# A change to a kernel

A Trainium2 kernel in raw Bass for eight cores. Each change is traced through the code before it is run; then its result is given, and at the end why.

## The inputs

From the reference program:

~~~python
D_MODEL = 1024
BATCH = 8
SEQ = 2048
DEPTH = 2
D_MIX = D_MODEL
GROUP_W = D_MIX // 4
CHUNK = 128
GM_HEADS = 4
GM_HEAD_DIM = GROUP_W // GM_HEADS
SSM_D_INNER = GROUP_W
SSM_HEAD_DIM = 64
SSM_HEADS = SSM_D_INNER // SSM_HEAD_DIM
SSM_GROUPS = 2
SSM_D_STATE = 128
SSM_CONV_K = 4
SSM_CONV_DIM = SSM_D_INNER + 2 * SSM_GROUPS * SSM_D_STATE
SSM_CHUNK = CHUNK
POOL_WINDOWS = (2, 4, 8, 16)
POOL_GROUPS = len(POOL_WINDOWS)
POOL_GROUP_DIM = GROUP_W // POOL_GROUPS
DA_HEADS = 4
DA_V_DIM = GROUP_W // DA_HEADS
DA_QK_DIM = DA_V_DIM // 2
Q_BLOCK = 128
D_FF = -(-8 * D_MODEL // (3 * 256)) * 256
GM_IN = 2 * GROUP_W
SSM_IN = SSM_D_INNER + SSM_CONV_DIM + SSM_HEADS
POOL_IN = GROUP_W
DA_IN = 3 * GROUP_W
D_IN = GM_IN + SSM_IN + POOL_IN + DA_IN
IN_SPLITS = (GM_IN, GM_IN + SSM_IN, GM_IN + SSM_IN + POOL_IN)
RMS_EPS = 1e-6
kernel_name = 'hybrid_parallel_heads_gmlp_ssd_pool_diffattn'
def setup_inputs(seed: int = 0) -> dict:
    key = jax.random.key(seed)
    ks = jax.random.split(key, 32)
    f32 = jnp.float32
    nrm = lambda k, shape, s: jax.random.normal(k, shape, f32) * s
    dt0 = jnp.exp(jax.random.uniform(ks[7], (DEPTH, SSM_HEADS), f32, math.log(1e-3), math.log(1e-1)))
    return {
        'x': jax.random.normal(ks[0], (BATCH, SEQ, D_MODEL), f32),
        'norm1_w': 1.0 + nrm(ks[1], (DEPTH, D_MODEL), 0.05),
        'w_in': nrm(ks[2], (DEPTH, D_MODEL, D_IN), D_MODEL ** -0.5),
        'gm_norm_w': 1.0 + nrm(ks[3], (DEPTH, GM_HEADS, GM_HEAD_DIM), 0.05),
        'gm_ws': nrm(ks[4], (DEPTH, GM_HEADS, CHUNK, CHUNK), CHUNK ** -0.5),
        'gm_bs': 1.0 + nrm(ks[5], (DEPTH, GM_HEADS, CHUNK), 0.05),
        'ssm_conv_w': nrm(ks[6], (DEPTH, SSM_CONV_DIM, SSM_CONV_K), SSM_CONV_K ** -0.5),
        'ssm_conv_b': nrm(ks[8], (DEPTH, SSM_CONV_DIM), 0.02),
        'ssm_dt_bias': dt0 + jnp.log(-jnp.expm1(-dt0)),
        'ssm_a_log': jnp.log(jax.random.uniform(ks[9], (DEPTH, SSM_HEADS), f32, 1.0, 16.0)),
        'ssm_d': 1.0 + nrm(ks[10], (DEPTH, SSM_HEADS), 0.1),
        'ssm_norm_w': 1.0 + nrm(ks[11], (DEPTH, SSM_D_INNER), 0.05),
        'pool_w': nrm(ks[12], (DEPTH, POOL_GROUPS, POOL_GROUP_DIM, POOL_GROUP_DIM), POOL_GROUP_DIM ** -0.5),
        'pool_scale': 1.0 + nrm(ks[13], (DEPTH, GROUP_W), 0.1),
        'da_q_norm_w': 1.0 + nrm(ks[14], (DEPTH, DA_QK_DIM), 0.05),
        'da_k_norm_w': 1.0 + nrm(ks[15], (DEPTH, DA_QK_DIM), 0.05),
        'da_lambda_q1': nrm(ks[16], (DEPTH, DA_QK_DIM), 0.1),
        'da_lambda_k1': nrm(ks[17], (DEPTH, DA_QK_DIM), 0.1),
        'da_lambda_q2': nrm(ks[18], (DEPTH, DA_QK_DIM), 0.1),
        'da_lambda_k2': nrm(ks[19], (DEPTH, DA_QK_DIM), 0.1),
        'da_subln_w': 1.0 + nrm(ks[20], (DEPTH, DA_V_DIM), 0.05),
        'w_out': nrm(ks[21], (DEPTH, D_MIX, D_MODEL), D_MIX ** -0.5),
        'norm2_w': 1.0 + nrm(ks[22], (DEPTH, D_MODEL), 0.05),
        'ffn_w_gate': nrm(ks[23], (DEPTH, D_MODEL, D_FF), D_MODEL ** -0.5),
        'ffn_w_up': nrm(ks[24], (DEPTH, D_MODEL, D_FF), D_MODEL ** -0.5),
        'ffn_w_down': nrm(ks[25], (DEPTH, D_FF, D_MODEL), D_FF ** -0.5),
    }
~~~

## The kernel

This version passes the check below. Parts that the changes do not touch are left out, as marked.

~~~python
import math
from contextlib import ExitStack
import numpy as np
import concourse.bass as bass
import concourse.mybir as mybir
from concourse.bass_utils import run_bass_kernel_spmd
F32 = mybir.dt.float32
BF16 = mybir.dt.bfloat16
U8 = mybir.dt.uint8
AF = mybir.ActivationFunctionType
ALU = mybir.AluOpType
AX = mybir.AxisListType
PSUM_NAME = 'ps'
def _esize(dt):
    if dt == F32:
        return 4
    if dt == BF16:
        return 2
    if dt == U8:
        return 1
    raise ValueError(str(dt))
def boxes(ap):
# ... lines 23 to 61 left out
    def __init__(self, no, n, banks):
        self.no, self.n, self.banks, self.bank = no, n, banks, None
    def view(self):
        v = LazyAP(self, ())
        return v[:, 0, :] if self.n == 1 else v
class LazyAP:
    def __init__(self, tile, steps):
        self.tile, self.steps = tile, steps
    def __getitem__(self, idx):
        return LazyAP(self.tile, self.steps + (lambda a: a[idx],))
    def bitcast(self, dt):
        return LazyAP(self.tile, self.steps + (lambda a: a.bitcast(dt),))
    def rearrange(self, pat, **kw):
        return LazyAP(self.tile, self.steps + (lambda a: a.rearrange(pat, **kw),))
    def unsqueeze(self, d):
        return LazyAP(self.tile, self.steps + (lambda a: a.unsqueeze(d),))
    def to_broadcast(self, shape):
        return LazyAP(self.tile, self.steps + (lambda a: a.to_broadcast(shape),))
    def at(self, ps, bank):
        a = ps[:, bank:bank + self.tile.n, :]
        for f in self.steps:
            a = f(a)
        return a
class Psum:
    ap = None
def real(x):
    return x.at(Psum.ap, x.tile.bank) if isinstance(x, LazyAP) else x
def width(ap):
    if isinstance(ap, LazyAP):
        ap = ap.at(Psum.ap, 0)
    n = 1
    for st, cnt in ap.ap[1:]:
        n *= cnt
    return n
def solid(ap):
    if isinstance(ap, (tuple, LazyAP)):
        return True
    es = _esize(ap.dtype)
    dims = [(abs(st), cnt) for st, cnt in list(ap.ap)[1:] if cnt > 1 and st != 0]
    n = es
    for st, cnt in dims:
        n *= cnt
    return n == sum(b[4] - b[3] for b in boxes(ap)) or ap.tensor.name == PSUM_NAME
def carve(lst, plo, phi, lo, hi):
    out = []
    for r in lst:
        if plo <= r[0] and r[1] <= phi and lo < r[3] and r[2] < hi:
            if r[2] < lo:
                out.append(r[:3] + (lo,) + r[4:])
            if hi < r[3]:
                out.append(r[:2] + (hi,) + r[3:])
        else:
            out.append(r)
    return out
class Op:
    def __init__(self, eng, thunk, rds, wrs, dur, tab=None, key=None, lat=0.0, guards=()):
        self.eng, self.thunk, self.dur, self.tab, self.key, self.lat = eng, thunk, dur, tab, key, lat
        self.ards, self.awrs = rds, wrs
        self.rds = [b for a in rds for b in boxes(a)]
        self.wrs = [b for a in wrs for b in boxes(a)]
        self.full = all(solid(a) for a in wrs)
        self.grd = [b for a in guards for b in boxes(a)]
        self.tiles = [a.tile for a in list(rds) + list(wrs) if isinstance(a, LazyAP)]
    def place(self):
        if self.tiles:
            self.rds = [b for a in self.ards for b in boxes(real(a))]
            self.wrs = [b for a in self.awrs for b in boxes(real(a))]
class Prog:
    ENGS = ('pe', 'act', 'dve', 'pool', 'sp')
    def __init__(self, nc, sem_alloc):
        self.nc = nc
        self.sem_alloc = sem_alloc
        self.atoms = []
        self.open = None
        self.bias = 0.0
        self.prio = []
        self.semh = {}
        self.ntile = 0
        self.guards = ()
        for e in ('pe', 'act', 'dve', 'pool'):
            self.semh['c_' + e] = sem_alloc('c_' + e)
    def tile(self, banks, n=1):
        self.ntile += 1
        return Tile(self.ntile, n, banks).view()
    def begin(self):
        self.open = []
    def end(self):
        self.atoms.append(self.open)
        self.prio.append(self.bias)
        self.open = None
    def add(self, op):
        if self.open is not None:
            assert not self.open or self.open[0].eng == op.eng
            self.open.append(op)
        else:
            self.atoms.append([op])
            self.prio.append(self.bias)
    def op(self, eng, thunk, rds=(), wrs=(), dur=0.2, tab=None):
        rds = [r for r in rds if r is not None and not isinstance(r, (int, float))]
        self.add(Op(eng, thunk, rds, list(wrs), dur, tab, guards=self.guards))
        self.guards = ()
    def dma(self, queue, out, in_, key, rds=(), wrs=(), kb=64.0):
        dur = 0.95 if queue == 'pool' else 0.1
        self.add(Op(queue, lambda e: e.dma_start(out=out, in_=in_), list(rds), list(wrs), dur, None, 'd_' + key, kb))
# ... lines 166 to 192 left out
    LAT = {('pe', 'pe'): 0.0, ('pe', 'act'): 0.26, ('pe', 'dve'): 0.26}
    def lat(self, a, b):
        if a == b:
            return 0.0 if a == 'pe' else 0.06
        return self.LAT.get((a, b), 0.12)
    def schedule(self):
# ... lines 199 to 237 left out
        TABS = {'exp': (0, 6), 'tanh': (0, 18), 'ln': (6,), 'silu': (18,)}
# ... lines 239 to 385 left out
    def resolve(self, eng, need):
        waits = []
        own = 'c_' + eng
        K = self.K[eng]
# ... lines 390 to 404 left out
    def emit(self, block):
        semh = self.semh
        plan = self.plan
        def run(engname, e):
            for waits, thunk, tok in plan[engname]:
                alone = list(waits) if thunk is None else list(waits[:-1])
                for k in range(0, len(alone), 2):
                    w_ins = e.wait_ge(semh[alone[k][0]], alone[k][1])
                    if k + 1 < len(alone):
                        w_ins._wait_ge(semh[alone[k + 1][0]], alone[k + 1][1])
                if thunk is None:
                    continue
                ins = thunk(e)
                if waits:
                    s, v = waits[-1]
                    ins._wait_ge(semh[s], v)
                ins.then_inc(semh[tok[0]], 16 if tok[0].startswith('d_') else 1)
        @block.tensor
        def _(e):
            run('pe', e)
        @block.scalar
        def _(e):
            run('act', e)
        @block.vector
        def _(e):
            run('dve', e)
        @block.gpsimd
        def _(e):
            run('pool', e)
        @block.sync
        def _(e):
            run('sp', e)
    def mm(self, out, lhsT, rhs, start=True, stop=True, dur=None):
        n = width(rhs)
        d = max(n, 64) / 2400.0 + 0.003
        if rhs.dtype == F32:
            d *= 4
        self.op('pe', lambda e: e.matmul(real(out), lhsT, rhs, start=start, stop=stop), [lhsT, rhs], [out],
                d if dur is None else dur)
    def transpose(self, out, in_, ident):
        self.op('pe', lambda e: e.transpose(real(out), in_, ident), [in_, ident], [out], 0.06)
    TAB = {AF.Exp: 'exp', AF.Ln: 'ln', AF.Tanh: 'tanh', AF.Silu: 'silu'}
    def act(self, out, in_, func, bias=None, scale=None):
        kw = {}
        rd = [in_]
        d = 0.175 + width(in_) * 0.000833
        if bias is not None:
            kw['bias'] = bias
            rd.append(bias)
        if scale is not None:
            kw['scale'] = scale
            rd.append(scale)
        d += 0.093 * sum(not isinstance(r, (int, float)) for r in rd[1:])
        self.op('act', lambda e: e.activation(out, real(in_), func, **kw), rd, [out], d, self.TAB.get(func))
    def vdur(self, eng, n):
        if eng == 'pool':
            return 0.1 + n * 0.0021
        return 0.165 + n / 960.0
    def tt(self, eng, out, in0, in1, op):
        d = 1.0 if op == ALU.pow else self.vdur(eng, width(out))
        self.op(eng, lambda e: e.tensor_tensor(out, real(in0), real(in1), op), [in0, in1], [out], d)
    def ts(self, eng, out, in0, s1, s2=None, op0=ALU.mult, op1=None):
        kw = {}
        if op1 is not None:
            kw['op1'] = op1
        self.op(eng, lambda e: e.tensor_scalar(out, real(in0), s1, s2, op0, **kw), [in0, s1, s2], [out],
                self.vdur(eng, width(out)))
    def stt(self, out, in0, scalar, in1, op0, op1):
        self.op('dve', lambda e: e.scalar_tensor_tensor(out, real(in0), scalar, real(in1), op0, op1), [in0, scalar, in1], [out],
                0.06 + self.vdur('dve', width(out)))
    def copy(self, eng, out, in_):
        if eng == 'act':
            self.op(eng, lambda e: e.copy(out, real(in_)), [in_], [out], 0.175 + width(out) * 0.000833)
        else:
            self.op(eng, lambda e: e.tensor_copy(out, real(in_)), [in_], [out], self.vdur(eng, width(out)))
    def memset(self, eng, out, val):
        self.op(eng, lambda e: e.memset(out, val), [], [out], 0.1 + width(out) * 0.001)
    def recip(self, out, in_):
        self.op('dve', lambda e: e.reciprocal(out, real(in_)), [in_], [out], 0.165 + width(in_) / 960.0)
    def rsum(self, out, in_):
        self.op('dve', lambda e: e.reduce_sum(out, in_, AX.X), [in_], [out], 0.155 + width(in_) / 960.0)
D = 1024
L = 2048
NT = 16
NS = 4
DIN = 2564
DFF = 2816
NJ = DFF // 128
EPS = 1e-6
SM_SCALE = 32 ** -0.5
SLOPES = [2.0 ** (-8.0 * (h + 1) / 4) for h in range(4)]
POOL_WINDOWS = (2, 4, 8, 16)
NEGV = -30000.0
GELU_C = 0.7978845608028654
CP_N1W, CP_N2W, CP_CONVW, CP_DCOL, CP_SSMNW, CP_PSCALE, CP_QNW, CP_KNW, CP_SUBLN = 0, 8, 16, 40, 42, 44, 46, 47, 48
NCOLP = 49
RP_GMNW, RP_DTB, RP_ALOG, RP_LQ1, RP_LK1, RP_LQ2, RP_LK2 = 0, 256, 260, 264, 296, 328, 360
NROWP = 392
CF_U, CF_SL, CF_ALIBI, CF_INVWIN, CF_INVC16, CF_M6, CF_M4 = 0, 128, 256, 324, 326, 358, 360
NCF = 362
CB_IDENT, CB_U, CB_NEG, CB_BD32, CB_BD64, CB_HEAD, CB_CB, CB_SEL = 0, 128, 256, 384, 512, 640, 644, 650
NCB = 682
def make_consts():
    cf = np.zeros((128, NCF), np.float32)
    cb = np.zeros((128, NCB), np.float32)
    j = np.arange(128)[:, None]
    l = np.arange(128)[None, :]
    cf[:, CF_U:CF_U + 128] = (j <= l)
    cf[:, CF_SL:CF_SL + 128] = (j > l)
    for h in range(4):
        for e in range(17):
            cf[:, CF_ALIBI + h * 17 + e] = SLOPES[h] * (np.arange(128) - 128.0 * e)
    for c in range(2):
        for p in range(128):
            win = POOL_WINDOWS[2 * c + p // 64]
            cf[p, CF_INVWIN + c] = 1.0 / win
            for t in range(16):
                cf[p, CF_INVC16 + c * 16 + t] = 1.0 / min(t + 1, win)
    cf[0:6, CF_M6] = 1.0
    cf[6:12, CF_M6 + 1] = 1.0
    cf[0:4, CF_M4] = 1.0
    cf[4:8, CF_M4 + 1] = 1.0
    cb[:, CB_IDENT:CB_IDENT + 128] = np.eye(128)
    cb[:, CB_U:CB_U + 128] = (j <= l)
    cb[:, CB_NEG:CB_NEG + 128] = np.where(j <= l, 0.0, NEGV)
    cb[:, CB_BD32:CB_BD32 + 128] = (j // 32 == l // 32)
    cb[:, CB_BD64:CB_BD64 + 128] = (j // 64 == l // 64)
    for p in range(8):
        cb[p, CB_HEAD + p % 4] = 1.0
    for p in range(12):
        cb[p, CB_CB + p % 6] = 1.0
    for p in range(96):
        cb[p, CB_SEL + p % 32] = 1.0
    return cf, cb
class Bump:
    def __init__(self, buf, base, limit):
        self.buf, self.off, self.limit = buf, base, limit
    def alloc(self, shape, dt):
        n = 1
        for s in shape:
            n *= s
        nb = n * _esize(dt)
        off = (self.off + 31) // 32 * 32
        assert off + nb <= self.limit, (off, nb, self.limit)
        self.off = off + nb
        v = self.buf[:, off:off + nb].bitcast(dt)
        if len(shape) == 2:
            v = v.rearrange("p (a b) -> p a b", a=shape[0])
        elif len(shape) == 3:
            v = v.rearrange("p (a b c) -> p a b c", a=shape[0], b=shape[1])
        return v
KB = 1024
TMP_BYTES = 3 * KB
NRING = 5
NACT = 5
NSG = 2
def build(nlayers=2):
    nc = bass.Bass("TRN2", target_bir_lowering=False)
    def din(name, shape):
        return nc.dram_tensor(name, list(shape), F32, kind="ExternalInput").ap()
    x_d = din("xT", [D, L])
    w_in_d = din("w_in", [2, D, DIN])
    w_out_d = din("w_out", [2, D, D])
    wg_d = din("ffn_w_gate", [2, D, DFF])
    wu_d = din("ffn_w_up", [2, D, DFF])
    wd_d = din("ffn_w_down", [2, DFF, D])
    wsT_d = din("gm_wsT", [2, 4, 128, 128])
    gbs_d = din("gm_bs", [2, 4, 128])
    cvb_d = din("ssm_conv_b", [2, 6, 128])
    poolw_d = din("pool_w", [2, 4, 64, 64])
    colp_d = din("colp", [2, 128, NCOLP])
    rowp_d = din("rowp", [2, 1, NROWP])
    cf_d = din("cf", [128, NCF])
    cb_d = din("cb", [128, NCB])
    out_d = nc.dram_tensor("out", [D, L], F32, kind="ExternalOutput").ap()
    xs_d = nc.dram_tensor("xspill", [D, L], F32, kind="Internal").ap()
    rows8 = lambda ap: ap.rearrange("(c p) t -> p c t", p=128)
    x_rows, out_rows, xs_rows = rows8(x_d), rows8(out_d), rows8(xs_d)
    es = ExitStack()
    def sb(name, shape, dt):
        return es.enter_context(nc.sbuf_tensor("s_" + name, list(shape), dt))
    P = Prog(nc, lambda name: es.enter_context(nc.semaphore(name)))
    xr = sb("x", [128, 64 * KB], U8)
    hT = sb("hT", [128, 2, 2, 8, 512], BF16)
    hb = hT[:].rearrange("p h s c t -> p (h s c t)").bitcast(U8)
    mt = sb("mix", [128, 16 * KB], U8)
    rg = sb("ring", [128, NRING * 8 * KB], U8)
    wx = sb("wx", [128, 8 * KB], U8)
    tp = sb("tmp", [128, TMP_BYTES], U8)
    kT = sb("k", [128, 2, L], BF16)
    vb = sb("v", [128, NT, 4, 66], BF16)
    ptx = sb("pt", [128, 2, 512], BF16)
    rsm = sb("rsm", [128, 2, 8], F32)
    ssb = sb("ssb", [128, 2, 8], F32)
    actr = sb("act", [128, NACT, 512], BF16)
    sgr = sb("sg", [128, NSG, 512], F32)
    sgb = sgr[:].rearrange("p a b -> p (a b)").bitcast(U8)
    actb = actr[:].rearrange("p a b -> p (a b)").bitcast(U8)
    xT = xr[:].bitcast(F32).rearrange("p (s c t) -> p s c t", s=NS, c=8)
    mixT = mt[:].bitcast(BF16).rearrange("p (s c t) -> p s c t", s=2, c=8)
    cF = sb("cF", [128, NCF], F32)
    cB = sb("cB", [128, NCB], BF16)
    onesb = sb("onesb", [128, 128], BF16)
    colp = sb("colp", [128, NCOLP], F32)
    rowp = sb("rowp", [128, NROWP], F32)
    small = sb("small", [128, 32], F32)
    cvb = sb("cvb", [12, 128], BF16)
    gbs = sb("gbs", [8, 128], BF16)
    wsTm = sb("wsTm", [128, 4, 128], BF16)
    wdt = sb("wdt", [128, 8, 4], BF16)
    dtp = sb("dtp", [128, 6, 32], F32)
    atm3 = tp[:, 1024:1024 + 384].bitcast(F32)
    R3 = sb("R3", [128, 128], BF16)
    hist = sb("hist", [128, 2, 16], F32)
    carry = sb("carry", [128, 6, 4], BF16)
    wbd = sb("wbd", [128, 2, 128], BF16)
    dws = sb("dws", [128, 6, 4, 128], BF16)
    Sst = sb("Sst", [128, 256], F32)
    Sbf = sb("Sbf", [128, 256], BF16)
    Psum.ap = es.enter_context(nc.psum_tensor(PSUM_NAME, [128, 8, 512], F32))
    identb = cB[:, CB_IDENT:CB_IDENT + 128]
    Ub = cB[:, CB_U:CB_U + 128]
    NEGb = cB[:, CB_NEG:CB_NEG + 128]
    bd32b = cB[:, CB_BD32:CB_BD32 + 128]
    bd64b = cB[:, CB_BD64:CB_BD64 + 128]
    Uf = cF[:, CF_U:CF_U + 128]
    SLf = cF[:, CF_SL:CF_SL + 128]
    neghalf = small[:, 31:32]
    lo64, hi64 = slice(0, 64), slice(64, 128)
    h4 = lambda ap: ap.rearrange("p (h d) -> p h d", h=4)
    g22 = lambda ap: ap.rearrange("p (g r l) -> p g r l", g=2, r=2)
    def view(buf, off, shape, dt):
        return Bump(buf, off, off + 64 * KB).alloc(shape, dt)
    def load_w(dst, src, key):
        n = 1
        for st, cnt in dst.ap:
            n *= cnt
        P.dma('pool', dst, src, key, wrs=[dst], kb=n * 4 / 1000.0)
    P.dma('sp', cF[:], cf_d, 'cf', wrs=[cF[:]], kb=250)
    P.dma('pool', cB[:], cb_d, 'cb', wrs=[cB[:]], kb=450)
    P.memset('dve', onesb[:], 1.0)
    P.memset('dve', neghalf, -0.5)
    P.memset('dve', vb[:, :, :, 64:65], 1.0)
    def load_params(li):
        P.dma('sp', colp[:], colp_d[li], 'colp', wrs=[colp[:]], kb=25)
        P.dma('sp', rowp[:], rowp_d[li].partition_broadcast(128), 'rowp', wrs=[rowp[:]], kb=200)
    def mm8(out, lhs, rhs, guards=(), step=8):
        for d0 in range(0, 8, step):
            P.begin()
            for dc in range(d0, d0 + step):
                P.guards = guards
                P.mm(out, lhs(dc), rhs(dc), start=(dc == 0), stop=(dc == 7))
            P.end()
    def norm_slab(S, h, s, nw_off, bufs, banks, sq_eng):
        sq, rs = bufs
        b = P.tile(banks)
        for c in range(8):
# ... lines 662 to 666 left out
            if c == 0:
                P.guards = [rs]
            P.mm(b, onesb[:], q, start=(c == 0), stop=(c == 7))
        P.act(rs, b, AF.Ln, scale=1.0 / D, bias=EPS)
        P.act(rs, rs, AF.Exp, scale=-0.5)
        for c in range(8):
            P.stt(hT[:, h, s, c, :], xT[:, S, c, :], colp[:, nw_off + c:nw_off + c + 1], rs, ALU.mult, ALU.mult)
    def hilo(dst, f32t, hi, m0, m1):
        P.copy('dve', hi, f32t)
        P.tt('dve', f32t, f32t, hi, ALU.subtract)
        P.ts('dve', hi, hi, m0, None, op0=ALU.mult)
        P.stt(dst, f32t, m1, hi, ALU.mult, ALU.add)
    lam2, neglam, qnws, subc, dcol = small[:, 0:2], small[:, 2:3], small[:, 3:4], small[:, 4:5], small[:, 5:7]
    Ab = small[:, 8:12]
    def layer_params(li, pbuf, pbase):
        lam_init = 0.8 - 0.6 * math.exp(-0.3 * li)
        load_w(wsTm[:], wsT_d[li].rearrange("h s t -> s h t"), 'wsT')
        for cc in range(2):
            P.memset('pool', wbd[:, cc, :], 0.0)
            for gg in range(2):
                load_w(wbd[gg * 64:(gg + 1) * 64, cc, gg * 64:(gg + 1) * 64], poolw_d[li][2 * cc + gg], 'wbd')
        tb = Bump(pbuf, pbase, pbase + 6 * KB)
        cf2 = tb.alloc([128], F32)[0:12]
        ch2 = tb.alloc([128], BF16)[0:12]
        for r in range(2):
            P.dma('sp', cf2[6 * r:6 * r + 6], cvb_d[li], 'cvb', wrs=[cf2[6 * r:6 * r + 6]], kb=6)
        hilo(cvb[:], cf2, ch2, cF[0:12, CF_M6:CF_M6 + 1], cF[0:12, CF_M6 + 1:CF_M6 + 2])
        gf2 = tb.alloc([128], F32)[0:8]
        gh2 = tb.alloc([128], BF16)[0:8]
        lt = tb.alloc([32], F32)
        for r in range(2):
            P.dma('sp', gf2[4 * r:4 * r + 4], gbs_d[li], 'gbs', wrs=[gf2[4 * r:4 * r + 4]], kb=2)
        P.ts('dve', gf2, gf2, 0.5, None, op0=ALU.mult)
        hilo(gbs[:], gf2, gh2, cF[0:8, CF_M4:CF_M4 + 1], cF[0:8, CF_M4 + 1:CF_M4 + 2])
        P.stt(wsTm[:], wsTm[:], 0.5, Ub.unsqueeze(1).to_broadcast([128, 4, 128]), ALU.mult, ALU.mult)
        for k, (ra, rb) in enumerate(((RP_LQ1, RP_LK1), (RP_LQ2, RP_LK2))):
            P.tt('dve', lt, rowp[:, ra:ra + 32], rowp[:, rb:rb + 32], ALU.mult)
            P.rsum(lam2[:, k:k + 1], lt)
        P.act(lam2, lam2, AF.Exp)
        P.tt('dve', neglam, lam2[:, 1:2], lam2[:, 0:1], ALU.subtract)
        P.ts('dve', neglam, neglam, -lam_init, None, op0=ALU.add)
        P.ts('dve', qnws, colp[:, CP_QNW:CP_QNW + 1], SM_SCALE, None, op0=ALU.mult)
        P.ts('dve', subc, colp[:, CP_SUBLN:CP_SUBLN + 1], 1.0 - lam_init, None, op0=ALU.mult)
        P.ts('dve', dcol, colp[:, CP_DCOL:CP_DCOL + 2], 0.5, None, op0=ALU.mult)
        P.act(Ab, rowp[:, RP_ALOG:RP_ALOG + 4], AF.Exp)
        P.ts('dve', Ab, Ab, -1.0, None, op0=ALU.mult)
        for cb in range(6):
            for kk in range(4):
                cw = CP_CONVW + cb * 4 + kk
                P.ts('dve', dws[:, cb, kk, :], identb, colp[:, cw:cw + 1], None, op0=ALU.mult)
        P.memset('dve', carry[:], 0.0)
        P.memset('dve', hist[:], 0.0)
        P.memset('dve', Sst[:], 0.0)
        P.memset('dve', Sbf[:], 0.0)
    def mixing(li, h):
        first = li == 0 and h == 0
        win = w_in_d[li]
        xsrc = x_rows if li == 0 else xs_rows
        r0, r1, ex = h * 32 * KB, h * 32 * KB + 16 * KB, 32 * KB
        ring = lambda k: k * 8 * KB
# ... lines 727 to 729 left out
        def win_piece(c0, n):
            return win[:, c0:c0 + n].rearrange("(c p) n -> p c n", p=128)
        if h == 0:
            load_params(li)
        if li == 0:
            for s in range(2):
                S = 2 * h + s
                for hc in range(4):
                    cs = slice(hc * 2, hc * 2 + 2)
                    P.dma('sp', xT[:, S, cs, :], x_rows[:, cs, S * 512:(S + 1) * 512], 'xin%d' % s, wrs=[xT[:, S, cs, :]], kb=512)
        wV = view(mt, 8 * KB + 2 * KB, [8, 260], BF16)
        wA = view(wx, 0, [8, 512], BF16)
# ... lines 742 to 746 left out
        for s in range(2):
            norm_slab(2 * h + s, h, s, CP_N1W, nbuf, m1, ['act', 'pool'] * 4 if li == 0 else ['act'] * 8)
        pw1 = win_piece(1540, 256)
        for k in range(2):
# ... lines 751 to 756 left out
        if h == 0:
            if first:
                layer_params(li, xr, ex + 24 * KB)
            else:
                layer_params(li, xr, r1 + 8 * KB)
        dtr, dtm, dt8, atm, acs, dte = [dtp[:, k, :] for k in range(6)]
        for t in range(8):
            s, tl = t // 4, slice((t % 4) * 128, (t % 4) * 128 + 128)
            T = 8 * h + t
            b = P.tile(m1)
            mm8(b[:, 0:260], lambda dc: hT[:, h, s, dc, tl], lambda dc: wV[:, dc, :], [vb[:, T], dtr])
            P.copy('act' if t % 2 else 'dve', vb[:, T, :, 0:64], h4(b[:, 0:256]))
            P.tt('dve', dtr[:, t * 4:t * 4 + 4], b[:, 256:260], rowp[:, RP_DTB:RP_DTB + 4], ALU.add)
        v3 = lambda ap: ap.rearrange("p (c h) -> p c h", h=4)
        P.act(dtm, dtr, AF.Abs)
        P.act(dtm, dtm, AF.Exp, scale=-1.0)
        P.act(dtm, dtm, AF.Ln, bias=1.0)
        P.ts('dve', dtr, dtr, 0.0, None, op0=ALU.max)
        P.tt('dve', dtm, dtm, dtr, ALU.add)
        P.ts('dve', dt8, dtm, 0.125, None, op0=ALU.mult)
        P.tt('dve', v3(atm), v3(dtm), Ab.unsqueeze(1).to_broadcast([128, 8, 4]), ALU.mult)
        for k in range(3):
            P.copy('dve', atm3[:, 32 * k:32 * k + 32], atm)
        bX = P.tile(m1)
        P.begin()
        P.guards = [acs, dte]
        P.mm(bX[:, 0:32], Uf, atm)
        P.mm(bX[:, 32:64], SLf, atm)
        P.mm(bX[0:96, 128:256], atm3, Uf)
        P.end()
        P.copy('dve', acs, bX[:, 0:32])
# ... lines 788 to 792 left out
        P.copy('dve', q2, q3)
        P.tt('dve', R3[64:96, :], q3[64:96], q2[64:96], ALU.subtract)
        P.copy('dve', R3[0:32, :], q1[0:32])
        P.copy('dve', R3[32:64, :], q2[32:64])
        NA = 4 if first else 2
        ab = Bump(rg, ring(0), ring(2)) if first else Bump(xr, r1, r1 + 8 * KB)
        abuf = [(ab.alloc([512], F32), ab.alloc([256], F32), ab.alloc([256], BF16), ab.alloc([256], BF16)) for _ in range(NA)]
        for t in range(8):
            s, tl = t // 4, slice((t % 4) * 128, (t % 4) * 128 + 128)
            a, sv, vnb, yab = abuf[t % NA]
            ssv = small[:, 12 + 4 * (t % 4):16 + 4 * (t % 4)]
            pa = P.tile(m1)
            mm8(pa, lambda dc: hT[:, h, s, dc, tl], lambda dc: wA[:, dc, :], [a])
            P.act(a, pa, AF.Square, scale=0.044715 ** 0.5)
            P.stt(a, a, 1.0, pa, ALU.add, ALU.mult)
            P.act(a, a, AF.Tanh, scale=GELU_C)
            P.stt(a, a, 1.0, pa, ALU.add, ALU.mult)
            P.tt('pool', sv, a[:, 256:512], a[:, 256:512], ALU.mult)
            P.rsum(ssv, h4(sv))
            P.ts('dve', ssv, ssv, 1.0 / 64, 4.0 * EPS, op0=ALU.mult, op1=ALU.add)
            P.tt('pool', ssv, ssv, neghalf.to_broadcast([128, 4]), ALU.pow)
            P.tt('pool', h4(sv), h4(a[:, 256:512]), ssv.unsqueeze(2).to_broadcast([128, 4, 64]), ALU.mult)
            P.tt('pool', vnb, sv, rowp[:, RP_GMNW:RP_GMNW + 256], ALU.mult)
            pg = P.tile(m1)
            P.begin()
            P.guards = [yab]
            P.mm(pg[:, 0:256], gbs[:], cB[0:8, CB_HEAD:CB_HEAD + 4].unsqueeze(2).to_broadcast([8, 4, 64]), start=True, stop=False)
            for hh in range(4):
                P.mm(pg[:, hh * 64:(hh + 1) * 64], wsTm[:, hh, :], vnb[:, hh * 64:(hh + 1) * 64], start=False, stop=(hh == 3))
            P.end()
            P.tt('dve', yab, a[:, 0:256], pg[:, 0:256], ALU.mult)
            pt = pg[:, 256:384].bitcast(BF16).rearrange("p (j t) -> p j t", j=2)
            P.begin()
            for j in range(2):
                P.transpose(pt[:, j, :], yab[:, j * 128:(j + 1) * 128], identb)
            P.end()
            P.copy('act', mixT[:, s, 0:2, tl], pt)
        cbp = Bump(rg, ring(2), ring(3)) if first else Bump(xr, r1 + 8 * KB, r1 + 16 * KB)
        pcx, L1, L2 = [cbp.alloc([528], F32) for _ in range(3)]
        pT = cbp.alloc([512], BF16)
        t16 = cbp.alloc([16], F32)
        def c_slab(s, cc):
            b = P.tile(m1)
            mm8(b, lambda dc: wC[dc // 4][:, dc % 4, cc * 128:(cc + 1) * 128], lambda dc: hT[:, h, s, dc, :], [pcx])
            P.copy('pool', pcx[:, 0:16], hist[:, cc, :])
            P.copy('act', pcx[:, 16:528], b)
            P.copy('pool', hist[:, cc, :], pcx[:, 512:528])
            def shadd(dst, src, k, o, prt=slice(0, 128)):
                P.tt('dve', dst[prt, o:528], src[prt, o:528], src[prt, o - k:528 - k], ALU.add)
            shadd(L1, pcx, 1, 1)
            if cc == 0:
# ... lines 844 to 848 left out
            for prt, Sx in ((lo64, L1), (hi64, L2)):
                P.stt(pT[prt, :], Sx[prt, 16:528], cF[prt, CF_INVWIN + cc:CF_INVWIN + cc + 1], pcx[prt, 16:528],
                      ALU.mult, ALU.subtract)
                if s == 0 and h == 0:
                    P.tt('dve', t16[prt, :], Sx[prt, 16:32], cF[prt, CF_INVC16 + cc * 16:CF_INVC16 + (cc + 1) * 16], ALU.mult)
                    P.tt('dve', pT[prt, 0:16], t16[prt, :], pcx[prt, 16:32], ALU.subtract)
            b = P.tile(m1)
            P.mm(b, wbd[:, cc, :], pT)
            P.act(mixT[:, s, 4 + cc, :], b, AF.Identity, scale=colp[:, CP_PSCALE + cc:CP_PSCALE + cc + 1])
        for s in range(2):
            for cc in range(2):
                c_slab(s, cc)
        sb_ = Bump(xr, r1, r1 + 8 * KB)
        slabs = [tuple(sb_.alloc([2, 512], BF16) for _ in range(4))]
        sets = []
        for buf, lo in [(rg, ring(3)), (rg, ring(4))] if first else [(xr, r1 + 8 * KB)]:
            q = Bump(buf, lo, lo + 8 * KB)
            sets.append((q.alloc([512], F32), q.alloc([512], F32), q.alloc([512], BF16), q.alloc([512], BF16),
                         q.alloc([256], BF16), q.alloc([256], BF16), q.alloc([256], BF16)))
        if first:
            q = Bump(xr, r1 + 8 * KB, r1 + 16 * KB)
            slabs.append(tuple(q.alloc([2, 512], BF16) for _ in range(4)))
        if first:
            tb = Bump(xr, r0 + 8 * KB, r0 + 12 * KB)
            th = [tb.alloc([512], F32) for _ in range(2)]
            tb = Bump(sgb, 0, 4 * KB)
        else:
            tb = Bump(wx, 0, 8 * KB)
            th = [tb.alloc([512], F32) for _ in range(2)]
        cin = [tb.alloc([516], BF16) for _ in range(2)]
        dsq = tb.alloc([512], BF16)
        Sm, drs = view(tp, 0, [256], F32), view(tp, KB, [512], F32)
        yg = [view(mt, k * 8 * KB + 6 * KB, [512], F32) for k in range(2)]
        nth = [0]
        def silu2(dst, src):
            t = th[nth[0] % 2]
            nth[0] += 1
            P.act(t, src, AF.Tanh, scale=0.5)
            P.stt(dst, t, 1.0, src, ALU.add, ALU.mult)
        def b1_z(s, zc):
            b = P.tile(m1)
            dst = slabs[s % len(slabs)][0][:, zc, :]
            mm8(b, lambda dc: wB1[:, dc, zc * 128:(zc + 1) * 128], lambda dc: hT[:, h, s, dc, :], [dst])
            silu2(dst, b)
        def b1_proj(s, cb):
            wp, col = (wB1, 256 + cb * 128) if cb < 2 else (wB2, (cb - 2) * 128)
            ci = cin[cb % 2]
            b = P.tile(m1)
            mm8(b, lambda dc: wp[:, dc, col:col + 128], lambda dc: hT[:, h, s, dc, :], [ci])
            P.copy('act', ci[:, 3:515], b)
            P.copy('pool', ci[:, 0:3], carry[:, cb, 0:3])
            P.copy('pool', carry[:, cb, 0:3], ci[:, 512:515])
        def b1_conv(s, cb):
            ci = cin[cb % 2]
            dst = slabs[s % len(slabs)][1 + cb // 2][:, cb % 2, :]
            b = P.tile(m1)
            P.begin()
            P.guards = [dst]
            P.mm(b, cvb[:], cB[0:12, CB_CB + cb:CB_CB + cb + 1].to_broadcast([12, 512]), start=True, stop=False)
            for kk in range(4):
                P.mm(b, dws[:, cb, kk, :], ci[:, kk:kk + 512], start=False, stop=(kk == 3))
            P.end()
            silu2(dst, b)
        def b2_chunk(c):
            s, cl = c // 4, slice((c % 4) * 128, (c % 4) * 128 + 128)
            zs, xsT, BT, CT = slabs[s % len(slabs)]
            t1, E, MT, Cdec, xdt, xdtw, Btm = sets[c % len(sets)]
            bt = P.tile(m1)
            pt = bt[:, 0:256].bitcast(BF16).rearrange("p (j t) -> p j t", j=4)
            P.begin()
            P.guards = [xdt, xdtw, Btm, MT]
            for j in range(2):
                P.transpose(pt[:, j, :], xsT[:, j, cl], identb)
            for j in range(2):
                P.transpose(pt[:, 2 + j, :], BT[:, j, cl], identb)
            for g in range(2):
                P.mm(bt[:, 256 + g * 128:256 + (g + 1) * 128], BT[:, g, cl], CT[:, g, cl])
            P.end()
            P.tt('dve', h4(xdt), pt[:, 0:2, :].rearrange("p a (h d) -> p (a h) d", h=2),
                 dt8[:, c * 4:c * 4 + 4].unsqueeze(2).to_broadcast([128, 4, 64]), ALU.mult)
            P.tt('pool', h4(xdtw), h4(xdt), dte[:, c * 4:c * 4 + 4].unsqueeze(2).to_broadcast([128, 4, 64]), ALU.mult)
            P.copy('act', Btm.rearrange("p (a n) -> p a n", a=2), pt[:, 2:4, :])
            br = P.tile(m1)
            P.begin()
            P.guards = [t1, E]
            for hh in range(4):
                P.mm(br[:, hh * 128:(hh + 1) * 128],
                     cB[0:96, CB_SEL + c * 4 + hh:CB_SEL + c * 4 + hh + 1].to_broadcast([96, 128]), R3[0:96, :])
            P.end()
            for hh in range(4):
                hl = slice(hh * 128, (hh + 1) * 128)
                P.stt(t1[:, hl], br[:, hl], acs[:, c * 4 + hh:c * 4 + hh + 1], NEGb, ALU.subtract, ALU.add)
            P.act(E, br, AF.Exp)
            P.act(t1, t1, AF.Exp)
            P.tt('dve', g22(MT), g22(t1),
                 bt[:, 256:512].rearrange("p (g l) -> p g l", g=2).unsqueeze(2).to_broadcast([128, 2, 2, 128]), ALU.mult)
            P.tt('pool', g22(Cdec), g22(E), CT[:, :, cl].unsqueeze(2).to_broadcast([128, 2, 2, 128]), ALU.mult)
            cd = E.rearrange("p (h l) -> p h l", h=4)[:, :, 127:128]
            P.tt('pool', h4(Sm), h4(Sst[:]), cd.to_broadcast([128, 4, 64]), ALU.mult)
            by = P.tile(m1)
            P.begin()
            for hh in range(4):
                P.mm(by[:, 256 + hh * 64:256 + (hh + 1) * 64], Btm[:, (hh // 2) * 128:(hh // 2 + 1) * 128],
                     xdtw[:, hh * 64:(hh + 1) * 64])
            P.end()
            P.begin()
            for hh in range(4):
                o = by[(hh % 2) * 64:(hh % 2 + 1) * 64, (hh // 2) * 128:(hh // 2 + 1) * 128]
                P.mm(o, xdt[:, hh * 64:(hh + 1) * 64], MT[:, hh * 128:(hh + 1) * 128], start=True, stop=False)
                P.mm(o, Sbf[:, hh * 64:(hh + 1) * 64], Cdec[:, hh * 128:(hh + 1) * 128], start=False, stop=True)
            P.end()
            P.tt('dve', Sst[:], Sm, by[:, 256:512], ALU.add)
            P.copy('act', Sbf[:], Sst[:])
            yl = slice((c % 4) * 128, (c % 4) * 128 + 128)
            for hc in range(2):
                P.stt(yg[hc][:, yl], xsT[:, hc, cl], dcol[:, hc:hc + 1], by[:, hc * 128:(hc + 1) * 128], ALU.mult, ALU.add)
        def ssd_norm(s, hc):
            zs = slabs[s % len(slabs)][0]
            P.tt('pool', yg[hc], yg[hc], zs[:, hc, :], ALU.mult)
            P.act(dsq, yg[hc], AF.Square)
            b = P.tile(m1)
            P.guards = [drs]
            P.mm(b, onesb[:], dsq)
            P.act(drs, b, AF.Ln, scale=1.0 / 128, bias=4.0 * EPS)
            P.act(drs, drs, AF.Exp, scale=-0.5)
            P.stt(mixT[:, s, 2 + hc, :], yg[hc], colp[:, CP_SSMNW + hc:CP_SSMNW + hc + 1], drs, ALU.mult, ALU.mult)
# ... lines 975 to 994 left out
        def d_proj(s, blk):
            k = (blk + blk // 2) % 2
            raw, qsq, qrs = raws[k], qsqs[k], qrss[k]
            b = P.tile(m2)
# ... lines 999 to 1001 left out
            b2 = P.tile(m2)
# ... lines 1003 to 1006 left out
            S = 2 * h + s
# ... lines 1008 to 1021 left out
        PT = [ptx, aq.alloc([2, 512], BF16)]
# ... lines 1023 to 1039 left out
        def att_S(s, hd, u):
# ... lines 1041 to 1043 left out
            b = P.tile(sbk, 2)
# ... lines 1045 to 1056 left out
        def att_V(acc, s, hd, u, pt):
            kb, c0, c1, diag, e, fst, fin = u
            P.begin()
            for c in range(2):
                for qb in range(c0 // 128, c1 // 128):
                    P.mm(acc[:, c, qb * 65:qb * 65 + 65], pt[:, c, qb * 128:qb * 128 + 128], vb[:, kb, hd, 0:65],
                         start=fst and qb == 0, stop=fin and qb == 3)
            P.end()
        def att_head(s, hd):
            acc = P.tile([6], 2)
# ... lines 1067 to 1080 left out
        def att_pair_end(s, pr):
# ... lines 1082 to 1088 left out
            b = P.tile(m2)
# ... lines 1090 to 1095 left out
        def w_out(s):
            S = 2 * h + s
# ... lines 1098 to 1102 left out
            for c in range(8):
                b = P.tile(m2)
# ... lines 1105 to 1116 left out
    def swiglu(li, h):
        last = li == nlayers - 1
        fb = [0, 1, 2, 3, 4, 5, 6, 7]
        def piece(shape):
            k = cnt['ring'] % NRING
            cnt['ring'] += 1
            return view(rg, k * 8 * KB, shape, BF16), 'f%d' % k
        for gi, (j0, n) in enumerate(groups):
            wg, kg = piece([8, n * 128])
            load_w(wg, wg_d[li][:, j0 * 128:(j0 + n) * 128].rearrange("(c p) n -> p c n", p=128), kg)
            wu, ku = piece([8, n * 128])
            load_w(wu, wu_d[li][:, j0 * 128:(j0 + n) * 128].rearrange("(c p) n -> p c n", p=128), ku)
            wd, kd = piece([n, D])
            load_w(wd, wd_d[li][j0 * 128:(j0 + n) * 128, :].rearrange("(j p) n -> p j n", p=128), kd)
            lastg = gi == len(groups) - 1
            for s in range(2):
                S = 2 * h + s
                al = []
                for jb in range(n):
# ... lines 1136 to 1140 left out
                    bg, bu = P.tile(fb), P.tile(fb)
                    mm8(bg, lambda dc: wg[:, dc, jb * 128:(jb + 1) * 128], lambda dc: hT[:, h, s, dc, :], [t], 2)
                    P.act(t, bg, AF.Tanh, scale=0.5)
                    P.stt(t, t, 1.0, bg, ALU.add, ALU.mult)
                    mm8(bu, lambda dc: wu[:, dc, jb * 128:(jb + 1) * 128], lambda dc: hT[:, h, s, dc, :], [a], 2)
                    P.stt(a, t, 0.5, bu, ALU.mult, ALU.mult)
                for c in range(8):
                    bd = P.tile(fb)
                    for j0_ in range(0, n, 2):
                        P.begin()
                        for jb in range(j0_, min(j0_ + 2, n)):
                            P.mm(bd, wd[:, jb, c * 128:(c + 1) * 128], al[jb], start=(jb == 0), stop=(jb == n - 1))
                        P.end()
                    P.tt('dve', xT[:, S, c, :], xT[:, S, c, :], bd, ALU.add)
                    if lastg and last:
                        P.dma('sp', out_rows[:, c, S * 512:(S + 1) * 512], xT[:, S, c, :], 'out%d' % (c % 4), rds=[xT[:, S, c, :]], kb=256)
                    if lastg and not last and c % 4 == 3:
                        cs = slice(c - 3, c + 1)
                        P.dma('sp', xs_rows[:, cs, S * 512:(S + 1) * 512], xT[:, S, cs, :], 'spill%d' % (2 * S + c // 4), rds=[xT[:, S, cs, :]],
                              wrs=[('xspill', 0, 128, S * 8 + c - 3, S * 8 + c + 1)], kb=1000)
    for li in range(nlayers):
        for h in range(2):
            P.bias = 2000.0
            mixing(li, h)
            P.bias = None
            swiglu(li, h)
    P.plan_waits(P.schedule())
    with nc.Block() as block:
        P.emit(block)
    es.close()
    return nc, P
def host_pack(inputs):
    f = lambda k: np.asarray(inputs[k], dtype=np.float32)
    colp = np.zeros((2, 128, NCOLP), np.float32)
    rowp = np.zeros((2, 1, NROWP), np.float32)
    p = np.arange(128)
    for l in range(2):
        colp[l, :, CP_N1W:CP_N1W + 8] = f('norm1_w')[l].reshape(8, 128).T
        colp[l, :, CP_N2W:CP_N2W + 8] = f('norm2_w')[l].reshape(8, 128).T
        colp[l, :, CP_CONVW:CP_CONVW + 24] = f('ssm_conv_w')[l].reshape(6, 128, 4).transpose(1, 0, 2).reshape(128, 24)
        for hc in range(2):
            colp[l, :, CP_DCOL + hc] = f('ssm_d')[l][2 * hc + p // 64]
        colp[l, :, CP_SSMNW:CP_SSMNW + 2] = f('ssm_norm_w')[l].reshape(2, 128).T
        colp[l, :, CP_PSCALE:CP_PSCALE + 2] = f('pool_scale')[l].reshape(2, 128).T
        colp[l, :, CP_QNW] = f('da_q_norm_w')[l][p % 32]
        colp[l, :, CP_KNW] = f('da_k_norm_w')[l][p % 32]
        colp[l, :, CP_SUBLN] = f('da_subln_w')[l][p % 64]
        rowp[l, 0, RP_GMNW:RP_GMNW + 256] = f('gm_norm_w')[l].reshape(256)
        rowp[l, 0, RP_DTB:RP_DTB + 4] = f('ssm_dt_bias')[l]
        rowp[l, 0, RP_ALOG:RP_ALOG + 4] = f('ssm_a_log')[l]
        rowp[l, 0, RP_LQ1:RP_LQ1 + 32] = f('da_lambda_q1')[l]
        rowp[l, 0, RP_LK1:RP_LK1 + 32] = f('da_lambda_k1')[l]
        rowp[l, 0, RP_LQ2:RP_LQ2 + 32] = f('da_lambda_q2')[l]
        rowp[l, 0, RP_LK2:RP_LK2 + 32] = f('da_lambda_k2')[l]
    cf, cb = make_consts()
    return {
        "w_in": np.ascontiguousarray(f('w_in')),
        "w_out": np.ascontiguousarray(f('w_out')),
        "ffn_w_gate": np.ascontiguousarray(f('ffn_w_gate')),
        "ffn_w_up": np.ascontiguousarray(f('ffn_w_up')),
        "ffn_w_down": np.ascontiguousarray(f('ffn_w_down')),
        "gm_wsT": np.ascontiguousarray(f('gm_ws').transpose(0, 1, 3, 2)),
        "gm_bs": np.ascontiguousarray(f('gm_bs')),
        "ssm_conv_b": np.ascontiguousarray(f('ssm_conv_b').reshape(2, 6, 128)),
        "pool_w": np.ascontiguousarray(f('pool_w')),
        "colp": colp,
        "rowp": rowp,
        "cf": cf,
        "cb": cb,
    }
_CACHE = {}
def kernel(**inputs):
    if 'nc' not in _CACHE:
        _CACHE['nc'] = build(2)[0]
    nc = _CACHE['nc']
    shared = host_pack(inputs)
    x = np.asarray(inputs['x'], dtype=np.float32)
    in_maps = []
    for b in range(8):
        m = dict(shared)
        m["xT"] = np.ascontiguousarray(x[b].T)
        in_maps.append(m)
    res = run_bass_kernel_spmd(nc, in_maps, core_ids=list(range(8)))
    out = np.stack([np.asarray(res.results[b]["out"], dtype=np.float32).T for b in range(8)], axis=0)
    return out
~~~

## The check

Each version is built for the chip and then run in the instruction-level simulator with its race detector on. The run must end, and the outputs must be finite and agree with the reference within bounds. A version can fail by a data race, a semaphore race, a deadlock, NaN or inf, wrong values, a read of memory that it has not written, or a refusal by the build. The simulator fills memory that was never written with NaN and refuses most reads of bytes that still belong to an earlier tile.

## Change 1, to the kernel above

~~~diff
--- before.py
+++ after.py
@@ -496,14 +496,14 @@
 POOL_WINDOWS = (2, 4, 8, 16)
 NEGV = -30000.0
 GELU_C = 0.7978845608028654
-CP_N1W, CP_N2W, CP_CONVW, CP_DCOL, CP_SSMNW, CP_PSCALE, CP_QNW, CP_KNW, CP_SUBLN = 0, 8, 16, 40, 42, 44, 46, 47, 48
-NCOLP = 49
+CP_N1W, CP_N2W, CP_CONVW, CP_DCOL, CP_SSMNW, CP_PSCALE, CP_QNW, CP_KNW, CP_SUBLN, CP_CONVB = 0, 8, 16, 40, 42, 44, 46, 47, 48, 49
+NCOLP = 55
 RP_GMNW, RP_DTB, RP_ALOG, RP_LQ1, RP_LK1, RP_LQ2, RP_LK2 = 0, 256, 260, 264, 296, 328, 360
 NROWP = 392
-CF_U, CF_SL, CF_ALIBI, CF_INVWIN, CF_INVC16, CF_M6, CF_M4 = 0, 128, 256, 324, 326, 358, 360
-NCF = 362
-CB_IDENT, CB_U, CB_NEG, CB_BD32, CB_BD64, CB_HEAD, CB_CB, CB_SEL = 0, 128, 256, 384, 512, 640, 644, 650
-NCB = 682
+CF_U, CF_SL, CF_ALIBI, CF_INVWIN, CF_INVC16, CF_M4 = 0, 128, 256, 324, 326, 358
+NCF = 360
+CB_IDENT, CB_U, CB_NEG, CB_BD32, CB_HEAD, CB_SEL = 0, 128, 256, 384, 512, 516
+NCB = 548
 def make_consts():
     cf = np.zeros((128, NCF), np.float32)
     cb = np.zeros((128, NCB), np.float32)
@@ -520,19 +520,14 @@
             cf[p, CF_INVWIN + c] = 1.0 / win
             for t in range(16):
                 cf[p, CF_INVC16 + c * 16 + t] = 1.0 / min(t + 1, win)
-    cf[0:6, CF_M6] = 1.0
-    cf[6:12, CF_M6 + 1] = 1.0
-    cf[0:4, CF_M4] = 1.0
-    cf[4:8, CF_M4 + 1] = 1.0
+    cf[96:100, CF_M4] = 1.0
+    cf[100:104, CF_M4 + 1] = 1.0
     cb[:, CB_IDENT:CB_IDENT + 128] = np.eye(128)
     cb[:, CB_U:CB_U + 128] = (j <= l)
     cb[:, CB_NEG:CB_NEG + 128] = np.where(j <= l, 0.0, NEGV)
     cb[:, CB_BD32:CB_BD32 + 128] = (j // 32 == l // 32)
-    cb[:, CB_BD64:CB_BD64 + 128] = (j // 64 == l // 64)
     for p in range(8):
-        cb[p, CB_HEAD + p % 4] = 1.0
-    for p in range(12):
-        cb[p, CB_CB + p % 6] = 1.0
+        cb[96 + p, CB_HEAD + p % 4] = 1.0
     for p in range(96):
         cb[p, CB_SEL + p % 32] = 1.0
     return cf, cb
@@ -570,7 +565,6 @@
     wd_d = din("ffn_w_down", [2, DFF, D])
     wsT_d = din("gm_wsT", [2, 4, 128, 128])
     gbs_d = din("gm_bs", [2, 4, 128])
-    cvb_d = din("ssm_conv_b", [2, 6, 128])
     poolw_d = din("pool_w", [2, 4, 64, 64])
     colp_d = din("colp", [2, 128, NCOLP])
     rowp_d = din("rowp", [2, 1, NROWP])
@@ -594,6 +588,7 @@
     kT = sb("k", [128, 2, L], BF16)
     vb = sb("v", [128, NT, 4, 66], BF16)
     ptx = sb("pt", [128, 2, 512], BF16)
+    uu = sb("uu", [128, 2, 512], F32)
     rsm = sb("rsm", [128, 2, 8], F32)
     ssb = sb("ssb", [128, 2, 8], F32)
     actr = sb("act", [128, NACT, 512], BF16)
@@ -608,17 +603,15 @@
     colp = sb("colp", [128, NCOLP], F32)
     rowp = sb("rowp", [128, NROWP], F32)
     small = sb("small", [128, 32], F32)
-    cvb = sb("cvb", [12, 128], BF16)
-    gbs = sb("gbs", [8, 128], BF16)
     wsTm = sb("wsTm", [128, 4, 128], BF16)
-    wdt = sb("wdt", [128, 8, 4], BF16)
     dtp = sb("dtp", [128, 6, 32], F32)
     atm3 = tp[:, 1024:1024 + 384].bitcast(F32)
     R3 = sb("R3", [128, 128], BF16)
+    gbs = R3[96:104, :]
     hist = sb("hist", [128, 2, 16], F32)
     carry = sb("carry", [128, 6, 4], BF16)
     wbd = sb("wbd", [128, 2, 128], BF16)
-    dws = sb("dws", [128, 6, 4, 128], BF16)
+    dws = sb("dws", [128, 6, 3, 128], BF16)
     Sst = sb("Sst", [128, 256], F32)
     Sbf = sb("Sbf", [128, 256], BF16)
     Psum.ap = es.enter_context(nc.psum_tensor(PSUM_NAME, [128, 8, 512], F32))
@@ -626,7 +619,6 @@
     Ub = cB[:, CB_U:CB_U + 128]
     NEGb = cB[:, CB_NEG:CB_NEG + 128]
     bd32b = cB[:, CB_BD32:CB_BD32 + 128]
-    bd64b = cB[:, CB_BD64:CB_BD64 + 128]
     Uf = cF[:, CF_U:CF_U + 128]
     SLf = cF[:, CF_SL:CF_SL + 128]
     neghalf = small[:, 31:32]
@@ -686,18 +678,13 @@
             for gg in range(2):
                 load_w(wbd[gg * 64:(gg + 1) * 64, cc, gg * 64:(gg + 1) * 64], poolw_d[li][2 * cc + gg], 'wbd')
         tb = Bump(pbuf, pbase, pbase + 6 * KB)
-        cf2 = tb.alloc([128], F32)[0:12]
-        ch2 = tb.alloc([128], BF16)[0:12]
-        for r in range(2):
-            P.dma('sp', cf2[6 * r:6 * r + 6], cvb_d[li], 'cvb', wrs=[cf2[6 * r:6 * r + 6]], kb=6)
-        hilo(cvb[:], cf2, ch2, cF[0:12, CF_M6:CF_M6 + 1], cF[0:12, CF_M6 + 1:CF_M6 + 2])
-        gf2 = tb.alloc([128], F32)[0:8]
-        gh2 = tb.alloc([128], BF16)[0:8]
+        gf2 = tb.alloc([128], F32)[96:104]
+        gh2 = tb.alloc([128], BF16)[96:104]
         lt = tb.alloc([32], F32)
         for r in range(2):
             P.dma('sp', gf2[4 * r:4 * r + 4], gbs_d[li], 'gbs', wrs=[gf2[4 * r:4 * r + 4]], kb=2)
         P.ts('dve', gf2, gf2, 0.5, None, op0=ALU.mult)
-        hilo(gbs[:], gf2, gh2, cF[0:8, CF_M4:CF_M4 + 1], cF[0:8, CF_M4 + 1:CF_M4 + 2])
+        hilo(gbs, gf2, gh2, cF[96:104, CF_M4:CF_M4 + 1], cF[96:104, CF_M4 + 1:CF_M4 + 2])
         P.stt(wsTm[:], wsTm[:], 0.5, Ub.unsqueeze(1).to_broadcast([128, 4, 128]), ALU.mult, ALU.mult)
         for k, (ra, rb) in enumerate(((RP_LQ1, RP_LK1), (RP_LQ2, RP_LK2))):
             P.tt('dve', lt, rowp[:, ra:ra + 32], rowp[:, rb:rb + 32], ALU.mult)
@@ -711,7 +698,7 @@
         P.act(Ab, rowp[:, RP_ALOG:RP_ALOG + 4], AF.Exp)
         P.ts('dve', Ab, Ab, -1.0, None, op0=ALU.mult)
         for cb in range(6):
-            for kk in range(4):
+            for kk in range(3):
                 cw = CP_CONVW + cb * 4 + kk
                 P.ts('dve', dws[:, cb, kk, :], identb, colp[:, cw:cw + 1], None, op0=ALU.mult)
         P.memset('dve', carry[:], 0.0)
@@ -816,7 +803,7 @@
             pg = P.tile(m1)
             P.begin()
             P.guards = [yab]
-            P.mm(pg[:, 0:256], gbs[:], cB[0:8, CB_HEAD:CB_HEAD + 4].unsqueeze(2).to_broadcast([8, 4, 64]), start=True, stop=False)
+            P.mm(pg[:, 0:256], gbs, cB[96:104, CB_HEAD:CB_HEAD + 4].unsqueeze(2).to_broadcast([8, 4, 64]), start=True, stop=False)
             for hh in range(4):
                 P.mm(pg[:, hh * 64:(hh + 1) * 64], wsTm[:, hh, :], vnb[:, hh * 64:(hh + 1) * 64], start=False, stop=(hh == 3))
             P.end()
@@ -879,6 +866,7 @@
         dsq = tb.alloc([512], BF16)
         Sm, drs = view(tp, 0, [256], F32), view(tp, KB, [512], F32)
         yg = [view(mt, k * 8 * KB + 6 * KB, [512], F32) for k in range(2)]
+        us = [uu[:, k, :] for k in range(2)]
         nth = [0]
         def silu2(dst, src):
             t = th[nth[0] % 2]
@@ -901,14 +889,17 @@
         def b1_conv(s, cb):
             ci = cin[cb % 2]
             dst = slabs[s % len(slabs)][1 + cb // 2][:, cb % 2, :]
+            u = us[cb % len(us)]
+            cw = CP_CONVW + cb * 4 + 3
+            P.ts('pool', u, ci[:, 3:515], colp[:, cw:cw + 1], colp[:, CP_CONVB + cb:CP_CONVB + cb + 1], op0=ALU.mult, op1=ALU.add)
             b = P.tile(m1)
             P.begin()
             P.guards = [dst]
-            P.mm(b, cvb[:], cB[0:12, CB_CB + cb:CB_CB + cb + 1].to_broadcast([12, 512]), start=True, stop=False)
-            for kk in range(4):
-                P.mm(b, dws[:, cb, kk, :], ci[:, kk:kk + 512], start=False, stop=(kk == 3))
+            for kk in range(3):
+                P.mm(b, dws[:, cb, kk, :], ci[:, kk:kk + 512], start=(kk == 0), stop=(kk == 2))
             P.end()
-            silu2(dst, b)
+            P.tt('dve', u, u, b, ALU.add)
+            silu2(dst, u)
         def b2_chunk(c):
             s, cl = c // 4, slice((c % 4) * 128, (c % 4) * 128 + 128)
             zs, xsT, BT, CT = slabs[s % len(slabs)]
@@ -1178,6 +1169,7 @@
         colp[l, :, CP_N1W:CP_N1W + 8] = f('norm1_w')[l].reshape(8, 128).T
         colp[l, :, CP_N2W:CP_N2W + 8] = f('norm2_w')[l].reshape(8, 128).T
         colp[l, :, CP_CONVW:CP_CONVW + 24] = f('ssm_conv_w')[l].reshape(6, 128, 4).transpose(1, 0, 2).reshape(128, 24)
+        colp[l, :, CP_CONVB:CP_CONVB + 6] = f('ssm_conv_b')[l].reshape(6, 128).T
         for hc in range(2):
             colp[l, :, CP_DCOL + hc] = f('ssm_d')[l][2 * hc + p // 64]
         colp[l, :, CP_SSMNW:CP_SSMNW + 2] = f('ssm_norm_w')[l].reshape(2, 128).T
@@ -1201,7 +1193,6 @@
         "ffn_w_down": np.ascontiguousarray(f('ffn_w_down')),
         "gm_wsT": np.ascontiguousarray(f('gm_ws').transpose(0, 1, 3, 2)),
         "gm_bs": np.ascontiguousarray(f('gm_bs')),
-        "ssm_conv_b": np.ascontiguousarray(f('ssm_conv_b').reshape(2, 6, 128)),
         "pool_w": np.ascontiguousarray(f('pool_w')),
         "colp": colp,
         "rowp": rowp,
~~~

### Trace

**Step 1. Hunks in order.**
- Constants: `CP_CONVB = 49`, `NCOLP = 55`; `CF_M6` goes, `CF_M4 = 358`, `NCF = 360`; `CB_BD64` and `CB_CB` go, `CB_HEAD = 512`, `CB_SEL = 516`, `NCB = 548`.
- `make_consts`: the M4 masks move to rows 96:100 and 100:104, and the head selector to rows 96 to 103.
- `build`: the `ssm_conv_b` input goes. `uu` [128, 2, 512] F32 is added. `cvb`, `gbs`, `wdt` and `bd64b` go, `gbs = R3[96:104, :]`, and `dws` has 3 taps.
- `layer_params`: the conv-bias path goes, the gate-bias staging moves to partitions 96:104, and 3 taps are built.
- `pg` group: its first matmul takes both operands at partition 96.
- `b1_conv`: tap 3 and the bias move to a Pool `ts` into `u`. Three matmuls remain, then a DVE add and `silu2(dst, u)`.
- `host_pack`: `CP_CONVB` columns are filled and the old input is dropped.

**Step 2. Do the constant columns overlap or run out?**
In `cF`, `CF_INVC16` covers 326 to 357 (2 × 16), and M4 takes 358 and 359, so 360 columns suffice. In `cB`, BD32 covers 384 to 511, HEAD 512 to 515 and SEL 516 to 547, which is 548. The highest SEL read is `c * 4 + hh` = 31, column 547. In `colp`, SUBLN is 48 and CONVB covers 49 to 54; the read for `cb = 5` is column 54. `cf_d`, `cb_d` and `colp_d` take their shapes from the same names. No column is shared.

**Step 3. Does SBUF still hold everything?**
Before, in bytes per partition: x 65536, hT 32768, mix 16384, ring 40960, wx 8192, tmp 3072, k 8192, v 8448, pt 2048, rsm and ssb 128, act 5120, sg 4096, cF 1448, cB 1364, onesb 256, colp 196, rowp 1568, small 128, cvb and gbs 512, wsTm 1024, wdt 64, dtp 768, R3 256, hist 128, carry 48, wbd 512, dws 6144, Sst 1024, Sbf 512. The sum is 210896.

The change adds 4096 (uu) and 24 (colp). It removes 512 (cvb, gbs), 64 (wdt), 1536 (dws), 268 (cB) and 8 (cF). The net is +1732, giving 212628. Rounding each tensor to 32 bytes adds 24 (cB), 4 (colp) and 16 (carry): 212672. The Trainium skill's SBUF page gives about 208 KiB usable after the descriptor scratch, which is 212992 bytes. The total fits by this count, narrowly; the skill's "about" leaves a small doubt.

**Step 4. Who writes `gbs`, and can R3 overwrite it?**
The printed R3 writes are `R3[64:96, :]`, `R3[0:32, :]` and `R3[32:64, :]`; the br matmul reads `R3[0:96, :]`. Rows 96 to 103 are written only by `hilo(gbs, ...)` in `layer_params`, called when `h == 0`. For `h == 1` the same layer's values remain, as they must. Lines 788 to 792 are left out, so any R3 write there is unseen. `Op` records reads and writes as boxes, and `carve` compares partition bounds `plo <= r[0] and r[1] <= phi`, so the row ranges are separate accesses. Layer 1's rewrite meets layer 0's `pg` readers through the declared operands `[lhsT, rhs]`. That closes the overwrite question on the printed lines.

**Step 5. Is the staging chain legal at partition 96?**
`gf2[4r:4r+4]` is partitions 96 to 99, then 100 to 103: four rows each from `gbs_d[li]`. The `ts` by 0.5, the copy, the subtract, and the masks from `cF[96:104]` all start at 96. The two SBUF inputs of each DVE instruction therefore share a quadrant, which avoids the skill's hang rule for VectorE. Row 96+p gets the bf16 high part for p < 4 and the residual for p ≥ 4. Each row is then selected by HEAD column `p % 4`, so head h sums rows 96+h and 100+h: the old arithmetic.

**Step 6. Is the matmul at row 96 legal, and does its bank stay ordered?**
`gbs` and `cB[96:104, ...]` both start at 96, with K = 8 inside the last 32 rows. The TensorE page permits row positions 0, 32, 64 and 96 matching the operands. The PSUM page warns about two different row tiles of one mode writing one bank at once. Here the next writers, `wsTm[:, hh, :]`, span all 128 rows, hence include row group 3, so they are not another 32-row tile beside it. The TensorE page has matmuls start and complete in program order. The first carries `start=True` over all 256 columns, so the later four add. This remains the least usual operand placement.

**Step 7. Is the convolution the same sum?**
For tap kk the window is `ci[:, kk:kk + 512]`. Tap 3 is `ci[:, 3:515]`, exactly what the `ts` multiplies by column `CP_CONVW + cb * 4 + 3`. For cb = 0 that is column 19; for cb = 3, 31; for cb = 5, 39, the last of 24. The bias column is `ssm_conv_b` reshaped (6, 128) and transposed, so partition p of column cb is channel cb·128+p. The matmuls run kk = 0, 1, 2 with `start` at 0 and `stop` at 2. `dws` holds exactly those three. `u + b` is the full result; `silu2` gives (tanh(u/2)+1)·u as before.

**Step 8. Is the Pool instruction legal, and are its inputs ready?**
`ci`, `colp` and `u` are all SBUF; nothing in PSUM is touched. Both [P, 1] scalars are fp32. `ts` puts `[in0, s1, s2]` in the reads, so the ACT write `ci[:, 3:515]` and the colp load are dependencies, and a layer-1 colp reload is recorded against this reader. Its Pool neighbours, the carry copies, work on the same partitions lane for lane, so the skill's warning about cross-core Pool reads does not apply.

**Step 9. Can `u` be overwritten while in use?**
Slots run 0, 1, 0, 1, 0, 1 for cb 0 to 5, and again in the next slab. Each access is declared: Pool writes, DVE reads and writes, then ACT and DVE read. The cb = 2 write thus conflicts with the cb = 0 reads by box. `schedule` and `resolve` are partly left out; they receive complete operands. Bytes of `uu` are first written by the full 512-column `ts`, so no read comes first.

**Step 10. Guards, PSUM and atoms.**
`P.ts` precedes `P.guards = [dst]`, so the guard still reaches the first matmul. The `ts` is outside `begin`/`end`, leaving the atom purely PE. The DVE add reads one PSUM input through `real(in1)`, within the one-PSUM-input rule. `tile` b is freed after that add, and `silu2` no longer uses it.

**Step 11. Removed names.**
`cvb`, `CB_CB` and `CF_M6` have no printed use left. `wdt` has none printed either, since `wV` carries the 260 columns. `bd64b` could only be used in unprinted lines, and those cannot be judged.

**Step 12. Forecast.**
No fault is found. The riskiest new access is the `pg` matmul from `R3[96:104, :]`; matching row positions and the declared R3 boxes close it. The narrow SBUF margin is the next risk. A pass is expected.

Verdict before the run: it passes the check (chance of passing: 85 in 100).

### Result

The version passed the check.

## Why change 1 passed

A near version was refused by the build:

~~~text
ValueError: Your last dimension for ssm_conv_b ap.ap=[[1, 128], [128, 6]] isn't contiguous! This results in O(n) DMAs for 1 element each. Fix or silence with `dma_start(..., allow_slow_non_contiguous=True)` or `with nc.allow_non_contiguous_dma(reason=...)`, which add [1, 1] padding
  line 434, in emit: @block.sync
  line 436, in _: run('sp', e)
  line 417, in run: ins = thunk(e)
  line 165, in <lambda>: self.add(Op(queue, lambda e: e.dma_start(out=out, in_=in_), list(rds), list(wrs), dur, None, 'd_' + key, kb))
~~~

From that version to this one (the hunks that bear on the fault; 2 others are left out):

~~~diff
--- before.py
+++ after.py
@@ -497,6 +497,6 @@
 NEGV = -30000.0
 GELU_C = 0.7978845608028654
-CP_N1W, CP_N2W, CP_CONVW, CP_DCOL, CP_SSMNW, CP_PSCALE, CP_QNW, CP_KNW, CP_SUBLN = 0, 8, 16, 40, 42, 44, 46, 47, 48
-NCOLP = 49
+CP_N1W, CP_N2W, CP_CONVW, CP_DCOL, CP_SSMNW, CP_PSCALE, CP_QNW, CP_KNW, CP_SUBLN, CP_CONVB = 0, 8, 16, 40, 42, 44, 46, 47, 48, 49
+NCOLP = 55
 RP_GMNW, RP_DTB, RP_ALOG, RP_LQ1, RP_LK1, RP_LQ2, RP_LK2 = 0, 256, 260, 264, 296, 328, 360
 NROWP = 392
@@ -566,5 +566,4 @@
     wsT_d = din("gm_wsT", [2, 4, 128, 128])
     gbs_d = din("gm_bs", [2, 4, 128])
-    cvb_d = din("ssm_conv_b", [2, 6, 128])
     poolw_d = din("pool_w", [2, 4, 64, 64])
     colp_d = din("colp", [2, 128, NCOLP])
@@ -681,5 +679,4 @@
                 load_w(wbd[gg * 64:(gg + 1) * 64, cc, gg * 64:(gg + 1) * 64], poolw_d[li][2 * cc + gg], 'wbd')
         tb = Bump(pbuf, pbase, pbase + 6 * KB)
-        P.dma('sp', cvb[:], cvb_d[li].rearrange("c p -> p c"), 'cvb', wrs=[cvb[:]], kb=3)
         gf2 = tb.alloc([128], F32)[96:104]
         gh2 = tb.alloc([128], BF16)[96:104]
@@ -895,5 +892,5 @@
             u = us[cb % len(us)]
             cw = CP_CONVW + cb * 4 + 3
-            P.ts('pool', u, ci[:, 3:515], colp[:, cw:cw + 1], cvb[:, cb:cb + 1], op0=ALU.mult, op1=ALU.add)
+            P.ts('pool', u, ci[:, 3:515], colp[:, cw:cw + 1], colp[:, CP_CONVB + cb:CP_CONVB + cb + 1], op0=ALU.mult, op1=ALU.add)
             b = P.tile(m1)
             P.begin()
@@ -1173,4 +1170,5 @@
         colp[l, :, CP_N2W:CP_N2W + 8] = f('norm2_w')[l].reshape(8, 128).T
         colp[l, :, CP_CONVW:CP_CONVW + 24] = f('ssm_conv_w')[l].reshape(6, 128, 4).transpose(1, 0, 2).reshape(128, 24)
+        colp[l, :, CP_CONVB:CP_CONVB + 6] = f('ssm_conv_b')[l].reshape(6, 128).T
         for hc in range(2):
             colp[l, :, CP_DCOL + hc] = f('ssm_d')[l][2 * hc + p // 64]
~~~

The bias now has to sit with the channel on the partition. `u` is [128, 512], and the Pool `ts` takes its second scalar as a [128, 1] column. The dangerous part is how that layout reaches SBUF.

The near version transposed during the load: `P.dma('sp', cvb[:], cvb_d[li].rearrange("c p -> p c"), ...)`. Its source pattern is the message's `[[1, 128], [128, 6]]`. The last dimension steps 128 elements, so each of 768 values would need its own descriptor, and the builder refuses it unless it is silenced with `allow_slow_non_contiguous=True` or `nc.allow_non_contiguous_dma`. That rule comes from the message. The DMA skill page agrees that a strided last dimension lowers to one descriptor per element, but gives it as a cost, not an error.

This version transposes on the host with `f('ssm_conv_b')[l].reshape(6, 128).T`, stored in `colp` columns 49 to 54. The already present `colp_d[li]` load brings in rows of `NCOLP = 55` contiguous elements, with no new DMA. The `ts` reads `CP_CONVB + cb`, column 49 to 54, and `colp` is in its declared reads, so the load is ordered before it.

Elsewhere the sum is unchanged: taps 0 to 2 stay on TensorE, and tap 3 uses `ci[:, 3:515]` with columns 19 to 39.

The trace in hindsight. The forecast was right. Step 7 decided it: the bias column mapping and the tap windows are correct. The SBUF total recounts to 210896 before and 212672 after rounding, leaving a narrow margin, and the result settles that doubt for this build. It likewise settles, for the build and the simulator, the `pg` matmul at partition 96, which step 6 left as the least usual placement. The trace never asked whether a load of the bias has a contiguous last dimension, the point where the near version broke; it only established the host layout. Step 4 (R3 writes), step 9 (`schedule`, `resolve`) and step 11 (`bd64b`) rested partly on left-out lines. Nothing here was run on a chip.

To carry over. When a per-row parameter becomes a per-partition column, check the last dimension of the DMA source: a transposing `rearrange` in the load can be refused by the builder, while a host-side transpose packed into an existing contiguous load is not.
